# A change to a kernel

A Trainium2 kernel in Tile for eight cores. Each change is traced through the code before it is run; then its result is given, and at the end why.

## The inputs

From the reference program:

~~~python
D_MODEL = 1024
BATCH = 1
SEQ = 256
DEPTH = 2
SSM_WIDTH = D_MODEL // 4
SSM_GROUP_CH = 16
SSM_GROUPS = SSM_WIDTH // SSM_GROUP_CH
SSM_STATE = 64
RET_HEAD_DIM = 64
RET_WIDTH = D_MODEL // 2
RET_HEADS = RET_WIDTH // RET_HEAD_DIM
SB_HEAD_DIM = 64
SB_WIDTH = D_MODEL // 4
SB_HEADS = SB_WIDTH // SB_HEAD_DIM
MIX_WIDTH = SSM_WIDTH + RET_WIDTH + SB_WIDTH
IN_COLS = SSM_WIDTH + 4 * RET_WIDTH + 3 * SB_WIDTH
RET_CHUNK = 128
SB_BLOCK = 128
ROPE_BASE = 10000.0
D_FF = 64 * ((8 * D_MODEL // 3 + 63) // 64)
D_FF_EXPERT = D_FF // 4
N_EXPERTS = 8
TOP_K = 2
N_DENSE = (DEPTH + 1) // 2
N_MOE = DEPTH // 2
ALPHA = (2.0 * DEPTH) ** 0.25
BETA_INIT = (8.0 * DEPTH) ** -0.25
LN_EPS = 1e-5
kernel_name = "hybrid_s5_retention_stickbreaking_moe"
F32 = jnp.float32
HI = lax.Precision.HIGHEST
~~~

The reference program's inputs, by name, type and shape, before any split over the cores:

~~~text
x: bfloat16 [1, 256, 1024]
w_in: bfloat16 [2, 1024, 3072]
ssm_lam_re: bfloat16 [2, 16, 64]
ssm_lam_im: bfloat16 [2, 16, 64]
ssm_log_dt: bfloat16 [2, 16]
ssm_b_re: bfloat16 [2, 16, 64, 16]
ssm_b_im: bfloat16 [2, 16, 64, 16]
ssm_c_re: bfloat16 [2, 16, 16, 64]
ssm_c_im: bfloat16 [2, 16, 16, 64]
ssm_d: bfloat16 [2, 256]
ssm_glu_w: bfloat16 [2, 256, 256]
ssm_glu_b: bfloat16 [2, 256]
ssm_norm_w: bfloat16 [2, 256]
ret_gn_w: bfloat16 [2, 512]
ret_gn_b: bfloat16 [2, 512]
sb_norm_w: bfloat16 [2, 256]
w_out: bfloat16 [2, 1024, 1024]
ln_mix_w: bfloat16 [2, 1024]
ln_mix_b: bfloat16 [2, 1024]
ffn_w_gate: bfloat16 [1, 1024, 2752]
ffn_w_up: bfloat16 [1, 1024, 2752]
ffn_w_down: bfloat16 [1, 2752, 1024]
moe_router: bfloat16 [1, 1024, 8]
moe_w_gate: bfloat16 [1, 8, 1024, 688]
moe_w_up: bfloat16 [1, 8, 1024, 688]
moe_w_down: bfloat16 [1, 8, 688, 1024]
ln_ffn_w: bfloat16 [2, 1024]
ln_ffn_b: bfloat16 [2, 1024]
~~~

## The kernel

This version passes the check below. Parts that the changes do not touch are left out, as marked.

~~~python
import numpy as np
import ml_dtypes
from concourse import mybir, bass
BF = mybir.dt.bfloat16
F32 = mybir.dt.float32
I32 = mybir.dt.int32
ALU = mybir.AluOpType
AF = mybir.ActivationFunctionType
AX = mybir.AxisListType
G8 = [list(range(8))]
ALPHA = float(4.0 ** 0.25)
EPS = 1e-5
W8 = ("core_a", "core_b", "hbm")
def input_shard_spec():
    n = None
    d = {}
    for k in ("ret_gn_w", "ret_gn_b"):
        d[k] = (n, W8)
    d["sb_norm_w"] = (n, ("core_b", "hbm"))
    d["w_out"] = (n, n, W8)
    d["ffn_w_gate"] = (n, n, W8)
    d["ffn_w_up"] = (n, n, W8)
# ... lines 23 to 25 left out
    return d
C_ID, C_T, C_ONE, C_G16, C_MEAN, C_J, C_ROPE, C_TRI, C_CW = 0, 128, 384, 388, 396, 524, 652, 908, 1036
C_SEL, C_OH, C_SB, C_MASK, C_W = 1036, 1040, 1048, 1304, 1688
def consts():
    a = np.zeros((128, C_CW), np.float64)
    c = np.zeros((8, 128, C_W - C_CW), np.float64)
    p = np.arange(128)
    t = np.arange(256)
    a[:, C_ID:C_ID + 128] = np.eye(128)
    a[:, C_J:C_J + 128] = (p[:, None] % 64 == p[None, :] % 64)
    inv = 10000.0 ** (-(np.arange(32)) / 32.0)
    ang = inv[:, None] * t[None, :]
    a[:, C_ROPE:C_ROPE + 256] = np.concatenate([np.cos(ang), np.cos(ang), -np.sin(ang), np.sin(ang)], 0)
    a[:, C_T:C_T + 256] = t[None, :]
    a[:, C_TRI:C_TRI + 128] = p[:, None] < p[None, :]
    a[p, C_G16 + p // 16] = 1.0 / 64
    a[:, C_ONE] = 1.0 / 64
    a[:, C_ONE + 1] = 1.0 / 1024
    a[:, C_MEAN:C_MEAN + 128] = 1.0 / 1024
    for r in range(8):
        g = 1.0 - 2.0 ** (-5.0 - r)
        rel = t[None, :] - p[:, None]
        m = np.where(rel >= 0, g ** np.maximum(rel, 0), 0.0) * 0.125
        o = C_MASK - C_CW
        c[r, :, o:o + 256] = m
        c[r, :, o + 256:o + 384] = m[:, 0:128]
        b = r // 4
        o = C_SB - C_CW
        c[r, :, o:o + 256] = np.where(t[None, :] < b * 128 + p[:, None], 0.0, -30000.0)
        c[r, :, C_OH - C_CW + r] = 1.0
        c[r, :, C_SEL - C_CW + b] = 0.125
        c[r, :, C_SEL - C_CW + 2 + b] = 1.0
    return a.astype(ml_dtypes.bfloat16), c.astype(ml_dtypes.bfloat16)
CAP = 128
MAG = 12582912.0
TWO = float(2 * np.pi)
def tiles_of(ff):
    n = (ff + 127) // 128
    base, rem = divmod(ff, n)
    sz = [base + (1 if i < rem else 0) for i in range(n)]
    return [(sum(sz[:i]), sz[i]) for i in range(n)]
def kernel(tc, ins, outs):
    nc = tc.nc
    ca, cb = consts()
    cdram = (nc.inline_tensor(ca, name="csta_k25"), nc.inline_tensor(cb, name="cstb_k25"))
    with tc.sbuf_pool(name="sbuf", bufs=1) as sb, tc.sbuf_pool(name="work", bufs=1) as wk, \
            tc.psum_pool(name="psum", bufs=7) as pp, tc.psum_pool(name="psw", bufs=1) as pw_:
        Kernel(tc, nc, ins, outs, cdram, sb, wk, pp, pw_).run()
class Kernel:
    def __init__(self, tc, nc, ins, outs, cdram, sb, wk, pp, pw_):
        self.pw_ = pw_
        self.tc, self.nc, self.ins, self.out, self.cdram = tc, nc, ins, outs[0], cdram
        self.sb, self.wk, self.pp = sb, wk, pp
    def ps(self, dt=F32):
        if dt == F32:
            return self.pp.tile([128, 512], F32, name="ps")
        return self.pp.tile([128, 1024], BF, name="ps")
    def warm(self, n):
        for _ in range(n):
            self.nc.tensor.matmul(self.pwarm[:, 0:256], self.wz[:, 0:128], self.wz[:, 0:256], start=True, stop=True)
    def fill(self, n):
        for _ in range(n):
            if self.fq:
                self.fq.pop(0)()
            else:
                self.warm(1)
    def gate(self, ap, e=None):
        (e or self.nc.vector).memset(ap, 0.0)
    def load_w(self, l, part):
        SP, pid = self.nc.sync, self.pid
        w = self.ins["w_in"][l].rearrange("(k p) c -> p k c", p=128)
        W = self.W[l]
# ... lines 98 to 110 left out
    def load_wo(self, l):
        SP = self.nc.sync
        w = self.ins["w_out"][l]
        t = self.WO[l]
        SP.dma_start(out=t[:, 0:2, :], in_=w[0:256].rearrange("(g p) c -> p g c", p=128))
        SP.dma_start(out=t[:, 2:6, :], in_=w[256:768].rearrange("(q j) c -> q j c", j=4))
        for u in range(2):
            SP.dma_start(out=t[u * 64:(u + 1) * 64, 6:10, :], in_=w[768:1024].rearrange("(q j) c -> q j c", j=4))
    def load_gu(self, g, wg, wu):
        SP = self.nc.sync
        SP.dma_start(out=g[:, :, 0, :], in_=wg.rearrange("(k p) f -> p k f", p=128))
        SP.dma_start(out=g[:, :, 1, :], in_=wu.rearrange("(k p) f -> p k f", p=128))
    def load_dn(self, d, wd, tl_, ff):
        SP = self.nc.sync
        n = len(tl_)
        n0 = sum(1 for t in tl_ if t[1] == tl_[0][1])
        z0 = tl_[0][1]
        SP.dma_start(out=d[0:z0, 0:n0, :], in_=wd[0:z0 * n0].rearrange("(k p) d -> p k d", p=z0))
        if n0 < n:
            z1 = tl_[-1][1]
            SP.dma_start(out=d[0:z1, n0:n, :], in_=wd[z0 * n0:ff].rearrange("(k p) d -> p k d", p=z1))
    def loads(self):
        nc, sb, ins = self.nc, self.sb, self.ins
        V, S, P, T, SP = nc.vector, nc.scalar, nc.gpsimd, nc.tensor, nc.sync
        S.preload_act_table_set("exp_and_others")
        self.wz = sb.tile([128, 256], BF, name="wz")
        V.memset(self.wz[:], 0.0)
        self.ones = sb.tile([128, 128], BF, name="ones")
        P.memset(self.ones[:], 1.0)
        self.pwarm = self.pw_.tile([128, 512], F32, name="pwarm")
        xr = ins["x"][0].rearrange("(b p) d -> p b d", p=128)
        self.xin = self.wk.tile([128, 2, 1024], BF, name="xin")
        cst = self.cst = sb.tile([128, C_W], BF, name="cst")
# ... lines 144 to 150 left out
        def tl(name, shape, dt=BF):
            s[name] = sb.tile(shape, dt, name=name)
            return s[name]
        self.ident = cst[:, C_ID:C_ID + 128]
        self.W = [sb.tile([128, 8, 10, 64], BF, name=f"w{l}") for l in range(2)]
        self.WO = [sb.tile([128, 10, 128], BF, name=f"wo{l}") for l in range(2)]
        self.ft, self.mt = tiles_of(344), tiles_of(688)
        self.FG = sb.tile([128, 8, 2, 344], BF, name="fg")
        self.FD = sb.tile([128, len(self.ft), 1024], BF, name="fd")
        self.MG = sb.tile([128, 8, 2, 688], BF, name="mg")
        self.MD = sb.tile([128, len(self.mt), 1024], BF, name="md")
        self.cbrow = sb.tile([128, 512], BF, name="cbrow")
# ... lines 163 to 169 left out
        with nc.allow_non_contiguous_dma("small params"):
            ldt = tl("ldt", [128, 2])
            for g in range(2):
                S.dma_start(out=ldt[g * 64:(g + 1) * 64, :],
                            in_=ins["ssm_log_dt"][:, bass.ds(pida + 8 * g, 1)].rearrange("l o -> o l").to_broadcast([64, 2]))
            for nm, k, e, pe in (("lre", "ssm_lam_re", P, pidp), ("lim", "ssm_lam_im", S, pida)):
                t = tl(nm, [128, 2])
                for g in range(2):
                    e.dma_start(out=t[g * 64:(g + 1) * 64, :],
# ... lines 179 to 195 left out
            self.DD = sb.tile([32, 2, 32], BF, name="DD")
            self.load_w(0, (0, 1, 2))
            SP.dma_start(out=cst[:, C_CW:C_W], in_=self.cdram[1][bass.ds(pid, 1), :, :].rearrange("o p w -> (o p) w"))
            self.load_w(0, (3,))
            SP.dma_start(out=cst[:, C_MEAN:C_CW], in_=self.cdram[0][:, C_MEAN:C_CW])
            self.load_wo(0)
            SP.dma_start(out=gluw[:, 0], in_=ins["ssm_glu_w"][0].rearrange("(g p) c -> p g c", p=128))
# ... lines 203 to 214 left out
    def swap_w(self, l, j):
        V, W = self.nc.vector, self.W[l]
        V.tensor_copy(W[:, :, 5 + 2 * j, 0:32], W[:, :, 4 + 2 * j, 32:64])
        V.tensor_copy(W[:, :, 5 + 2 * j, 32:64], W[:, :, 4 + 2 * j, 0:32])
    def center_sum(self, d, tl_, m):
        n = tl_[m][1]
        if m == 0:
            self.cacc = self.wk.tile([128, 8], F32, name="cdacc")
            self.nc.vector.memset(self.cacc[:], 0.0)
        junk = self.wk.tile([128, 1024], BF, name="cdj")
        self.nc.scalar.activation(junk[0:n], d[0:n, m, :], AF.Copy, scale=1.0 / 1024, accum_out=self.cacc[0:n, m:m + 1])
    def center_sub(self, d, tl_, m):
        n = tl_[m][1]
        self.nc.vector.tensor_scalar(d[0:n, m, :], d[0:n, m, :], self.cacc[0:n, m:m + 1], None, ALU.subtract)
    def pw(self, i):
        return self.npp[:, i, :]
    def prep_phase(self):
        nc, sb, s, pw = self.nc, self.sb, self.s, self.pw
        V, S = nc.vector, nc.scalar
        self.mhalf = sb.tile([128, 8], F32, name="mhalf")
        V.memset(self.mhalf[:], -0.5)
        self.zero = sb.tile([128, 1], F32, name="zero")
        V.memset(self.zero[:], 0.0)
        self.half = sb.tile([128, 1], F32, name="half")
        V.memset(self.half[:], 0.5)
        self.eps = sb.tile([128, 1], F32, name="eps")
        V.memset(self.eps[:], EPS)
        self.hpi = sb.tile([128, 1], F32, name="hpi")
        V.memset(self.hpi[:], float(np.pi / 2))
        self.npp = sb.tile([128, 24, 2], F32, name="npp")
        self.cosT = sb.tile([128, 2, 256], BF, name="cosT")
        self.sinT = sb.tile([128, 2, 256], BF, name="sinT")
        DT, R, OM, TU, RN, FR, AB, SN, CS = range(9)
# ... lines 248 to 251 left out
        S.activation(pw(R), pw(OM), AF.Exp)
        S.preload_act_table_set("silu_and_others")
        V.scalar_tensor_tensor(pw(TU), pw(DT), float(1.0 / (2 * np.pi)), s["lim"][:], ALU.mult, ALU.mult)
        V.tensor_scalar(pw(RN), pw(TU), MAG, MAG, ALU.add, ALU.subtract)
        V.tensor_tensor(pw(FR), pw(TU), pw(RN), ALU.subtract)
        V.scalar_tensor_tensor(pw(AB), pw(FR), -1.0, pw(FR), ALU.mult, ALU.max)
    def prep_table(self, l):
        nc, sb, s, pw = self.nc, self.sb, self.s, self.pw
        V, S = nc.vector, nc.scalar
        ph = self.wk.tile([128, 260], F32, name="th")[:, 0:256]
        rn = self.wk.tile([128, 260], F32, name="ww")[:, 0:256]
        ab = self.wk.tile([128, 260], F32, name="cum")[:, 0:256]
        V.tensor_scalar(ph, self.cst[:, C_T:C_T + 256], self.npp[:, 5, l:l + 1], None, ALU.mult)
        V.tensor_scalar(rn, ph, MAG, MAG, ALU.add, ALU.subtract)
        V.tensor_tensor(ph, ph, rn, ALU.subtract)
        V.scalar_tensor_tensor(ab, ph, -1.0, ph, ALU.mult, ALU.max)
        S.activation(self.sinT[:, l], ph, AF.Sin, scale=TWO)
        S.activation(self.cosT[:, l], ab, AF.Sin, scale=-TWO, bias=self.hpi[:])
    def prep_x(self):
        nc, sb, s = self.nc, self.sb, self.s
        V, S, T = nc.vector, nc.scalar, nc.tensor
        xT = self.xT0 = self.wk.tile([128, 8, 256], BF, name="f")
        for h in range(2):
            tx = self.ps(BF)
            for kk in range(4):
                for b in range(2):
                    T.transpose(tx[:, kk * 256 + b * 128: kk * 256 + (b + 1) * 128],
                                self.xin[:, b, (h * 4 + kk) * 128:(h * 4 + kk + 1) * 128], self.ident)
            xv = xT[:, h * 4:h * 4 + 4].rearrange("p k t -> p (k t)")
            V.tensor_copy(xv[:, 0:512], tx[:, 0:512])
            S.copy(xv[:, 512:1024], tx[:, 512:1024])
    def prep_b(self):
        sb, s, T, S = self.sb, self.s, self.nc.tensor, self.nc.scalar
        tb = self.ps(BF)
        self.BB = sb.tile([32, 2, 2, 128], BF, name="BB")
        for l in range(2):
            for ri in range(2):
                T.transpose(tb[0:32, (l * 2 + ri) * 128:(l * 2 + ri + 1) * 128], s["bN"][:, l, ri], self.ident)
        self.nc.vector.tensor_copy(self.BB[:].rearrange("p a b c -> p (a b c)"), tb[0:32, 0:512])
    def prep_kappa(self):
        s, pw = self.s, self.pw
        V, S = self.nc.vector, self.nc.scalar
        R, FR, AB, SN, CS = 1, 5, 6, 7, 8
        NR, NI, DEN, KR, NKR, KI, T1, T2, T3, T4 = range(9, 19)
        S.activation(pw(SN), pw(FR), AF.Sin, scale=TWO)
        S.activation(pw(CS), pw(AB), AF.Sin, scale=-TWO, bias=self.hpi[:])
# ... lines 298 to 316 left out
    def prep_c(self):
        sb, s, T, S = self.sb, self.s, self.nc.tensor, self.nc.scalar
        self.CC = sb.tile([128, 2, 3, 32], BF, name="CC")
        self.ct = sb.tile([128, 4, 32], F32, name="ct")
        tcn = self.ps(BF)
        for l in range(2):
            for ri in range(2):
                T.transpose(tcn[:, (l * 2 + ri) * 32:(l * 2 + ri + 1) * 32], s["cN"][:, l, ri], self.ident[0:32, 0:32])
        self.tcn = tcn
    def prep_out(self, l):
        nc, sb, s, npp = self.nc, self.sb, self.s, self.npp
        P = nc.gpsimd
        KR, KI = 12, 14
        c2 = self.wk.tile([128, 2, 2, 32], F32, name="c2")
        c = self.ct[:, 2 * l:2 * l + 2]
        P.tensor_tensor(c2[:, 0], c, npp[:, KR:KR + 2, l:l + 1].to_broadcast([128, 2, 32]), ALU.mult)
        P.tensor_tensor(c2[:, 1], c, npp[:, KI:KI + 1, l:l + 1].to_broadcast([128, 2, 32]), ALU.mult)
        P.tensor_tensor(self.CC[:, l, 0], c2[:, 0, 0], c2[:, 1, 1], ALU.subtract)
        P.tensor_tensor(self.CC[:, l, 2], c2[:, 0, 1], c2[:, 1, 0], ALU.subtract)
        P.tensor_tensor(self.CC[:, l, 1], c2[:, 1, 1], c2[:, 0, 0], ALU.subtract)
    def prep_small(self):
        s, V = self.s, self.nc.vector
        V.tensor_scalar(s["gn2"][:, 0], s["gnw"][:], 0.5, None, ALU.mult)
        V.tensor_scalar(s["gn2"][:, 1], s["gnb"][:], 0.5, None, ALU.mult)
        for b in range(2):
            V.tensor_scalar(s["sbw2"][:, b], s["sbw"][:], s["sel"][0:64, 2 + b:3 + b], None, ALU.mult)
        V.tensor_scalar(s["bglb"][:], s["glb"][:], 0.5, None, ALU.mult)
        V.tensor_scalar(s["bsnw"][:], s["snw"][:], 0.5, None, ALU.mult)
        V.tensor_copy(self.lnf[:], s["lnp"][:])
    def prep_x2a(self):
        s, T = self.s, self.nc.tensor
# ... lines 348 to 353 left out
        def small():
            T.matmul(self.pbm[:, 0:32], mean, s["lnb"][:].rearrange("p a k -> p (a k)"), start=True, stop=True)
            for b in range(2):
                T.transpose(tx[:, b * 128:(b + 1) * 128], s["xoin"][:, b, :], self.ident)
        self.fq.append(small)
    def prep_x2b(self, part):
        V, sb, wk, lnf = self.nc.vector, self.sb, self.wk, self.lnf
        if part:
            V.tensor_tensor(self.xo[:], self.xo[:], self.pxm[:, 0:256], ALU.subtract)
            V.tensor_scalar(self.xc[:], self.xo[:], ALPHA, None, ALU.mult)
            return
        self.xc = wk.tile([128, 256], F32, name="xc")
        self.xw = wk.tile([128, 256], F32, name="xw")
        self.xo = wk.tile([128, 256], F32, name="xo")
        V.tensor_copy(self.xo[:], self.xop[:, 0:256])
    def prep_router(self):
        s = self.s
        V = self.nc.vector
        oh = self.wk.tile([128, 8, 8], F32, name="oh")
        V.tensor_tensor(oh[:], s["rt"][:, :, 0:8],
                        self.cst[:, C_OH:C_OH + 8].unsqueeze(1).to_broadcast([128, 8, 8]), ALU.mult)
        own = self.wk.tile([128, 8], F32, name="own")
        V.tensor_reduce(own[:], oh[:], AX.X, ALU.add)
        V.tensor_copy(s["rt"][:, :, 8:9], own[:].unsqueeze(2))
    def prep_x2c(self):
        V, sb, lnf = self.nc.vector, self.sb, self.lnf
        bm = sb.tile([128, 4], F32, name="bm")
        V.tensor_reduce(bm[:], self.pbm[:, 0:32].rearrange("p (a k) -> p a k", a=4), AX.X, ALU.add)
        self.bc = sb.tile([128, 4], F32, name="bc")
        for wh in range(2):
            V.tensor_tensor(self.bc[:, wh:4:2], lnf[:, 2 * wh + 1, :], bm[:, wh:4:2], ALU.subtract)
        V.tensor_scalar(self.bc[:], self.bc[:], ALPHA, None, ALU.mult)
    def wsum_a(self, l):
        P, t = self.nc.gpsimd, self.WO[l]
        h = self.wsh = self.wk.tile([128, 10, 64], F32, name="wsh")
        P.tensor_tensor(h[:], t[:, :, 0:64], t[:, :, 64:128], ALU.add)
        P.tensor_tensor(h[:, :, 0:32], h[:, :, 0:32], h[:, :, 32:64], ALU.add)
    def wsum_b(self, l):
        cc, P, h = self.cc, self.nc.gpsimd, self.wsh
        acc = self.wacc[l]
        n = 16
        while n >= 1:
            o = h[:, :, 0:n] if n > 1 else acc[:].unsqueeze(2)
            P.tensor_tensor(o, h[:, :, 0:n], h[:, :, n:2 * n], ALU.add)
            n //= 2
        e = self.dst[f"w{l}"]
        self.wi = cc.remote_dma_broadcast_einops(e[:], acc[:], remote_sem=self.sem[f"w{l}"], repeat="R p f -> S p R f")
    def wo_center(self, l, n=10):
        cc, V = self.cc, self.nc.vector
        e = self.dst[f"w{l}"]
        cc.wait_inc(self.sem[f"w{l}"], self.wi, acquire=[e[:]])
        tot = self.wk.tile([128, 10], F32, name="wtot")
        V.tensor_reduce(tot[:], e[:].rearrange("p r f -> p f r"), AX.X, ALU.add)
        V.tensor_scalar(tot[:], tot[:], -1.0 / 1024, None, ALU.mult)
        t = self.WO[l]
        if n < 10:
            for j in range(n, 10):
                self.nc.scalar.activation(t[:, j], t[:, j], AF.Identity, bias=tot[:, j:j + 1])
            def rest():
                V.tensor_tensor(t[:, 0:n], t[:, 0:n], tot[:, 0:n].unsqueeze(2).to_broadcast([128, n, 128]), ALU.add)
            if l == 0:
                rest()
            else:
                self.wo_rest = rest
            return
        for a, b in ((0, 2), (2, 10)):
            V.tensor_tensor(t[:, a:b], t[:, a:b], tot[:, a:b].unsqueeze(2).to_broadcast([128, b - a, 128]), ALU.add)
    def pool_rstd(self, var_ps, n, nm):
        ve = self.wk.tile([128, 4], F32, name=nm + "e")
        self.nc.vector.tensor_scalar(ve[:, 0:n], var_ps, EPS, None, ALU.add)
        rs = self.wk.tile([128, 4], F32, name=nm + "r")
        self.nc.gpsimd.tensor_tensor(rs[:, 0:n], ve[:, 0:n], self.mhalf[:, 0:n], ALU.pow)
        return rs
    def bcast(self, cols, n, m):
        T = self.nc.tensor
        p = self.ps()
        for b in range(n):
            T.matmul(p[0:m, b * 128:(b + 1) * 128], cols[:, b:b + 1].to_broadcast([128, m]), self.identf[:],
                     start=True, stop=True)
        return p
    def mixer(self, l, xT):
        nc, sb, wk, s, cst, cc = self.nc, self.sb, self.wk, self.s, self.cst, self.cc
        V, S, P, T = nc.vector, nc.scalar, nc.gpsimd, nc.tensor
        ps, ident, w = self.ps, self.ident, self.W[l]
        rope = cst[:, C_ROPE:C_ROPE + 256]
        N = 257 if l else 256
        ks = (0, 1, 2, 3, 4, 5, 6, 7) if l else (0, 1, 4, 5, 2, 3, 6, 7)
        def proj(lh, t=None, a=0, b=8, c0=0, c1=None):
            t = t or ps()
            row = l == 1 and lh >= 2
            n = c1 or (256 if row else N)
            for i in range(a, b):
                k = ks[i]
                T.matmul(t[:, c0:n], w[:, k, lh:lh + 2, :].rearrange("p s c -> p (s c)"), xT[:, k, c0:n],
                         start=(i == 0), stop=(i == 7 and not row))
            if row and b == 8:
                c = (lh - 2) * 64
                T.matmul(t[:, 0:n], self.cbrow[:, c:c + 128], self.sdr[:], start=False, stop=True)
            return t
        def projv(bs=(0, 1), t=None):
            t = t or ps()
            for b in bs:
                for i, k in enumerate(ks):
                    T.matmul(t[:, b * 128:(b + 1) * 128], xT[:, k, b * 128:(b + 1) * 128],
                             w[:, k, 8:10, :].rearrange("p s c -> p (s c)"), start=(i == 0), stop=(i == 7 and l == 0))
                if l:
                    T.matmul(t[:, b * 128:(b + 1) * 128], self.sdr[:, b * 128:(b + 1) * 128],
                             self.cbrow[:, 384:512], start=False, stop=True)
            return t
        def evict(pt, nm):
            o = wk.tile([128, 256], BF, name=nm)
            if l == 0:
                S.copy(o[:], pt[:, 0:256])
            else:
                t = wk.tile([128, 256], F32, name="evt", bufs=2)
                V.tensor_tensor(t[:], pt[:, 0:256], self.rb[:], ALU.mult)
                V.tensor_scalar(o[:], t[:], pt[:, 256:257], None, ALU.add)
            return o
        def evict_rope(pt, nm):
            o = wk.tile([128, 256], BF, name=nm)
            V.tensor_tensor(o[:], pt[:, 0:256], rope if l == 0 else self.roperb[:], ALU.mult)
            return o
        pbu = ps()
        if l == 0:
            pd = proj(0)
        else:
            pd = proj(0, None, 0, 8, 0, 128)
            proj(0, pd, 0, 8, 128)
            self.norm_finish()
        if l == 0:
            self.prep_kappa()
            self.warm(4)
            ud = evict(pd, "ud")
            V.tensor_copy(s["sel"][:], self.cst[:, C_SEL:C_SEL + 4])
            u = ud[0:32]
            for ri in range(2):
# ... lines 490 to 494 left out
        else:
            rs = self.rs
            sdc = wk.tile([128, 2], BF, name="sdc")
            P.tensor_tensor(sdc[:], self.tot[:], rs[:, 0:2], ALU.mult)
            self.roperb = wk.tile([128, 256], F32, name="roperb")
# ... lines 500 to 504 left out
            self.sdr = wk.tile([128, 256], BF, name="sdr")
# ... lines 506 to 517 left out
        bu = wk.tile([128, 2, 256], BF, name="bu")
# ... lines 519 to 525 left out
        sqt = wk.tile([128, 128], F32, name="sqt")
        sq = wk.tile([128, 128], BF, name="sq")
# ... lines 528 to 530 left out
        gth = wk.tile([64, 256], BF, name="gth")
# ... lines 532 to 534 left out
        m1 = wk.tile([128, 2, 256], BF, name="m1")
        m2 = wk.tile([128, 2, 256], BF, name="m2")
        V.tensor_tensor(m1[:], bu[:], cosl, ALU.mult)
        V.tensor_tensor(m2[:], bu[:], sinl, ALU.mult)
        wr = wk.tile([128, 2, 256], BF, name="wr")
        V.tensor_tensor(wr[:, 0], m1[:, 0], m2[:, 1], ALU.add)
        V.tensor_tensor(wr[:, 1], m1[:, 1], m2[:, 0], ALU.subtract)
        z = wk.tile([128, 2, 256], BF, name="z")
        rcol = self.npp[:, 1, l:l + 1].to_broadcast([128, 256])
        V.tensor_tensor_scan(z[:, 0], rcol, wr[:, 0], 0.0, ALU.mult, ALU.add)
        if l:
            gk = wk.tile([128, 256], BF, name="gk")
# ... lines 547 to 556 left out
        py = ps()
# ... lines 558 to 562 left out
        sv = wk.tile([128, 2, 64], BF, name="sv")
        nsum = wk.tile([128, 2], F32, name="nsum")
        rv = wk.tile([128, 2, 64], BF, name="rv")
        th = wk.tile([128, 260], F32, name="th")[:, 0:256]
        S.activation(th, pz[:, 0:256], AF.Tanh, scale=0.5)
        ww = wk.tile([128, 260], F32, name="ww")[:, 0:256]
        S.activation(ww, th, AF.Identity, scale=-0.5, bias=self.half[:])
        q1 = wk.tile([128, 2, 256], BF, name="q1")
        q2 = wk.tile([128, 2, 256], BF, name="q2")
# ... lines 572 to 583 left out
        g = wk.tile([32, 256], BF, name="g")
# ... lines 585 to 587 left out
        else:
            vv = wk.tile([128, 2, 2, 64], F32, name="vv")
            for b in range(2):
                S.activation(vv[:, b], pv3[:, b], AF.Copy, scale=rs[:, b:b + 1])
            vr = vv[:, :, 0, :]
        cum = wk.tile([128, 260], F32, name="cum")
        V.memset(cum[:, 256:257], 1.0)
        V.tensor_tensor_scan(cum[:, 0:256][:, ::-1], ww[:, ::-1], self.zero[:].to_broadcast([128, 256]), 1.0,
                             ALU.mult, ALU.add)
        A = wk.tile([128, 256], BF, name="A")
        P.tensor_tensor(A[:], cum[:, 1:257], cum[:, 0:256], ALU.subtract)
        ga = self.dst[f"g{l}"]
        ig = cc.remote_dma_broadcast_einops(ga[:], g[:].rearrange_multi_partition("(h p) f -> h p f", h=2),
                                            remote_sem=self.sem[f"g{l}"], repeat="R h p f -> S (R p) h f")
        ins = self.ins
        if l == 0:
            self.gate(self.FG[0:1, 0, 0, 0:1], P)
            self.load_gu(self.FG, ins["ffn_w_gate"][0], ins["ffn_w_up"][0])
        else:
            self.gate(self.MD[0:1, 0, 0:1], P)
            self.load_dn(self.MD, ins["moe_w_down"][0, 0], self.mt, 688)
        if l == 0:
            V.tensor_copy(self.identf[:], ident)
            self.prep_small()
        if l == 0:
            self.wsum_b(0)
        if l == 0:
            self.prep_x2a()
        else:
            self.residual_mm(xT)
        tk = evict_rope(pk, "tk")
        self.fill(4)
        pk2 = ps()
        T.matmul(pk2[:, 0:256], cst[:, C_J:C_J + 128], tk[:], start=True, stop=True)
        tq = evict_rope(pq, "tq")
        V.tensor_reduce(nsum[:], vr, AX.X, ALU.add, negate=True)
        V.scalar_tensor_tensor(rv[:], nsum[:].unsqueeze(2).to_broadcast([128, 2, 64]), 1.0 / 64, vr, ALU.mult, ALU.add)
        rk = wk.tile([128, 256], BF, name="rk")
        S.copy(rk[:], pk2[:, 0:256])
        S.copy(sv[:], pv3[:, :, 1, :] if l == 0 else vv[:, :, 1, :])
        sg = wk.tile([64, 256], F32, name="sg")
        pat = ps(BF)
        for b in range(2):
            T.transpose(pat[:, b * 128:(b + 1) * 128], A[:, b * 128:(b + 1) * 128], ident)
        aT = wk.tile([128, 256], BF, name="aT")
        S.copy(aT[:], pat[:, 0:256])
        self.fill(2)
        psc = ps()
        T.matmul(psc[:, 0:256], rk[:, 0:128], tq[:], start=True, stop=True)
        T.matmul(psc[:, 256:384], rk[:, 128:256], tq[:, 128:256], start=True, stop=True)
        sc = wk.tile([128, 384], BF, name="sc")
        V.tensor_tensor(sc[:], psc[:, 0:384], cst[:, C_MASK:C_MASK + 384], ALU.mult)
        V.scalar_tensor_tensor(sg[:], gth[:], 1.0, gk[0:64], ALU.add, ALU.mult)
        self.fill(3)
        po = ps()
        T.matmul(po[0:64, 0:256], rv[:, 0], sc[:, 0:256], start=True, stop=False)
        T.matmul(po[0:64, 128:256], rv[:, 1], sc[:, 256:384], start=False, stop=True)
        osq = wk.tile([64, 256], BF, name="osq")
        S.activation(osq[:], po[0:64, 0:256], AF.Square)
        sgb = wk.tile([64, 256], F32, name="sgb")
# ... lines 648 to 651 left out
        bsq = wk.tile([64, 128], BF, name="bsq")
        S.activation(bsq[:], pob[0:64, 0:128], AF.Square)
        pvar = ps()
        for b in range(2):
            T.matmul(pvar[:, b:b + 1], osq[:, b * 128:(b + 1) * 128], cst[0:64, C_ONE:C_ONE + 1],
                     start=True, stop=True)
        T.matmul(pvar[:, 2:3], bsq[:], cst[0:64, C_ONE:C_ONE + 1], start=True, stop=True)
        self.fill(3)
        rsr = self.pool_rstd(pvar[:, 0:3], 3, "rs")
        ow = wk.tile([64, 256], F32, name="ow")
        V.scalar_tensor_tensor(ow[:], sg[:], s["gn2"][:, 0, l:l + 1], po[0:64, 0:256], ALU.mult, ALU.mult)
        if l:
            self.residual_v(0)
            self.residual_v(1)
        else:
            self.prep_x2b(0)
        ob = wk.tile([64, 2, 128], F32, name="ob")
        for b in range(2):
            S.activation(ob[:, b], pob[0:64, 0:128], AF.Copy, scale=s["sbw2"][:, b, l:l + 1])
        cc.wait_inc(self.sem[f"g{l}"], ig, acquire=[ga[:]])
        pg = ps()
        for m in range(2):
            for h in range(2):
                T.matmul(pg[:, m * 256:(m + 1) * 256], s["gluw"][:, l, h, m * 128:(m + 1) * 128], ga[:, h],
                         start=(h == 0), stop=(h == 1))
        gt = wk.tile([128, 2, 256], BF, name="gt")
        so = wk.tile([128, 2, 256], BF, name="so")
        ssq = wk.tile([128, 2, 256], BF, name="ssq")
        for m in range(2):
            S.activation(gt[:, m], pg[:, m * 256:(m + 1) * 256], AF.Tanh, scale=0.5, bias=s["bglb"][:, l, m:m + 1])
        S.preload_act_table_set("sqrt_and_others")
        prs = self.bcast(rsr, 3, 64)
        pv2 = ps()
        yr = wk.tile([64, 256], BF, name="yr")
        yt = wk.tile([64, 256], F32, name="yt")
        yb = wk.tile([64, 256], BF, name="yb")
        for m in range(2):
            V.scalar_tensor_tensor(so[:, m], gt[:, m], 1.0, ga[:, m], ALU.add, ALU.mult)
            V.tensor_tensor(ssq[:, m], so[:, m], so[:, m], ALU.mult)
            if m == 0:
                V.tensor_tensor(yt[:], ow[:], prs[0:64, 0:256], ALU.mult)
                P.tensor_tensor(yr[:], yt[:], sgb[:], ALU.add)
            self.fill(2)
            for b in range(2):
                T.matmul(pv2[:, (b * 2 + m) * 8:(b * 2 + m) * 8 + 8], ssq[:, m, b * 128:(b + 1) * 128],
                         cst[:, C_G16:C_G16 + 8], start=True, stop=True)
        self.fill(8)
        V.tensor_tensor(yb[:].rearrange("p (b t) -> p b t", b=2), ob[:],
                        prs[0:64, 256:384].unsqueeze(1).to_broadcast([64, 2, 128]), ALU.mult)
        ra, ba = self.dst[f"r{l}"], self.dst[f"b{l}"]
        ir = []
# ... lines 703 to 711 left out
        sd = wk.tile([128, 32], F32, name="sd")
        S.activation(sd[:], pv2[:, 0:32], AF.Sqrt, bias=self.eps[:])
        if l == 0:
            self.wo_center(0, 4)
        S.preload_act_table_set("silu_and_others")
        if l:
            for i in range(2):
                self.center_sum(self.MD, self.mt, i)
        ry = wk.tile([128, 32], F32, name="ry")
        V.reciprocal(ry[:], sd[:])
        rx = wk.tile([128, 32, 16], BF, name="rx")
        V.tensor_copy(rx[:], ry[:].unsqueeze(2).to_broadcast([128, 32, 16]))
        if l == 0:
            self.prep_x2b(1)
            self.prep_out(1)
            for i in range(3):
                P.tensor_copy(self.dst[f"x{i}"][:, :, 256:257], s["lnb"][:, i, :].unsqueeze(2))
        prg = ps()
        for m in range(2):
            for b in range(2):
                T.matmul(prg[:, m * 256 + b * 128:m * 256 + (b + 1) * 128],
                         rx[:, (b * 2 + m) * 8:(b * 2 + m) * 8 + 8].rearrange("p a c -> p (a c)"), ident,
                         start=True, stop=True)
        ys = wk.tile([128, 2, 256], BF, name="ys")
        for m in range(2):
            V.scalar_tensor_tensor(ys[:, m], so[:, m], s["bsnw"][:, l, m:m + 1], prg[:, m * 256:(m + 1) * 256],
# ... lines 738 to 749 left out
        for m in range(2):
            for h in range(2):
                T.matmul(pm[h][:, 0:128], wo[:, m], ys[:, m, hv[h]], start=False, stop=False)
        for h in range(2):
            for j in range(4):
                T.matmul(pm[h][:, 0:128], wo[:, 6 + j], ba[:, j, hv[h]], start=False, stop=(j == 3))
        return [p[:, 0:128] for p in pm]
    def ln(self, mm, i, warm=16):
        nc, sb, wk, s, cst, cc = self.nc, self.sb, self.wk, self.s, self.cst, self.cc
        V, S, P, T = nc.vector, nc.scalar, nc.gpsimd, nc.tensor
        l, wh = i // 2, i % 2
        lw = self.lnf[:, 2 * wh, l:l + 1]
        last = i == 3
        sx = wk.tile([128, 256], BF, name="sx")
        so = wk.tile([128, 2, 128], BF, name="sfo")
        r = wk.tile([128, 256], F32, name="lr")
        r2 = wk.tile([128, 256], BF, name="lr2")
        pst = self.ps()
        hv = [slice(h * 128, h * 128 + 128) for h in range(2)]
        xt = self.dst["fin" if last else f"x{i}"]
        ix = 0
        def resid(h):
            V.tensor_tensor(r[:, hv[h]], mm[h], self.xc[:, hv[h]], ALU.add)
            S.activation(r2[:, hv[h]], r[:, hv[h]], AF.Square)
        for h in range(2):
            V.scalar_tensor_tensor(sx[:, hv[h]], mm[h], lw, self.xw[:, hv[h]], ALU.mult, ALU.add)
            if last:
                pt = self.ps(BF)
                T.transpose(pt[:, 0:128], sx[:, hv[h]], self.ident)
            else:
                ix = cc.remote_dma_broadcast_einops(xt[:, :, hv[h]], sx[:, hv[h]],
                                                    remote_sem=self.sem[f"x{i}2" if h else f"x{i}"],
                                                    repeat="R p f -> S p R f")
            if wh:
                resid(h)
            if last:
                V.tensor_copy(so[:, h], pt[:, 0:128])
                if h == 0:
                    ix = cc.remote_dma_broadcast_einops(xt[:, :, 0, :], so[:, 0], remote_sem=self.sem["fin"],
                                                        repeat="R p f -> S p R f")
        if not wh:
# ... lines 791 to 794 left out
        if i == 2:
            pt = self.ps(BF)
            for b in range(2):
                T.transpose(pt[:, b * 128:(b + 1) * 128], sx[:, hv[b]], self.ident)
            V.tensor_copy(so[:].rearrange("p b f -> p (b f)"), pt[:, 0:256])
        self.warm((2, 3, 0, 0)[i])
        for b in range(2):
            T.matmul(pst[:, b:b + 1], r2[:, hv[b]], cst[:, C_ONE + 1:C_ONE + 2], start=True, stop=True)
        st = wk.tile([128, 2], F32, name="lst")
# ... lines 804 to 844 left out
    def norm_finish(self, rows=True):
        ix, i0, xt, sta, last, r, i = self.lnx
        cc, wk = self.cc, self.wk
        V, S = self.nc.vector, self.nc.scalar
        cc.wait_inc(self.sem[f"s{i}"], i0, acquire=[sta[:]])
        tot = wk.tile([128, 2], F32, name="ltot")
        V.tensor_reduce(tot[:], sta[:].rearrange("p r f -> p f r"), AX.X, ALU.add)
        self.rs = wk.tile([128, 4], F32, name="lrsr")
# ... lines 853 to 865 left out
    def norm_rows(self):
        pb = self.bcast(self.rs, 2, 128)
        self.rb = self.wk.tile([128, 256], F32, name="rb")
        self.nc.scalar.copy(self.rb[:], pb[:, 0:256])
    def fill_ffn0(self, m):
        if m == 0:
            for f in self.late:
                f()
        if m == 2:
            self.swap_w(1, 0)
            self.swap_w(1, 1)
    def fill_a2a(self, a):
        nc, sb, s = self.nc, self.sb, self.s
        V, S, T = nc.vector, nc.scalar, nc.tensor
        if a == 0:
            self.pcb = self.ps()
        pc = self.pcb
        for k in range(a, a + 4):
            T.matmul(pc[:, 0:512], s["lnb"][:, 1, k:k + 1].to_broadcast([128, 128]),
                     self.W[1][:, k, 2:10, :].rearrange("p s c -> p (s c)"), start=(k == 0), stop=(k == 7))
        if a:
            S.copy(self.cbrow[0:1], pc[0:1, 0:512])
    def fill_ln0(self):
        sb, s = self.sb, self.s
        S, T = self.nc.scalar, self.nc.tensor
# ... lines 891 to 894 left out
        self.cbr = sb.tile([128, 9], F32, name="cbr")
# ... lines 896 to 902 left out
    def residual_mm(self, xt):
        T, cst = self.nc.tensor, self.cst
        self.pres = self.ps()
        self.fq = [lambda k=k: T.matmul(self.pres[:, 0:256], cst[:, C_MEAN:C_MEAN + 128], xt[:, k, 0:256],
                                        start=(k == 0), stop=(k == 7)) for k in range(8)]
    def residual_v(self, part):
        wk, V = self.wk, self.nc.vector
        i = self.lni
        l, wh = i // 2, i % 2
        n = i + 1
        if part == 0:
            t = self.rt1 = wk.tile([128, 256], F32, name="rt1")
            V.scalar_tensor_tensor(t[:], self.r[:], self.lnf[:, 2 * wh, l:l + 1], self.pres[:, 0:256], ALU.mult, ALU.subtract)
            return
        t = self.rt1
        if part == 1:
            V.tensor_tensor(t[:], t[:], self.rb[:], ALU.mult)
            return
        self.xc = wk.tile([128, 256], F32, name="xc")
        self.xw = wk.tile([128, 256], F32, name="xw")
        V.tensor_scalar(self.xc[:], t[:], ALPHA, self.bc[:, i:i + 1], ALU.mult, ALU.add)
        V.tensor_scalar(self.xw[:], self.xc[:], self.lnf[:, 2 * (n % 2), n // 2:n // 2 + 1], None, ALU.mult)
    def ffn(self, xt, gu, dn, tl_, between=None):
        nc, sb, wk, cc = self.nc, self.sb, self.wk, self.cc
        V, S, P, T = nc.vector, nc.scalar, nc.gpsimd, nc.tensor
        ps = self.ps
        hs = []
        nt = len(tl_)
        for m, (off, n) in enumerate(tl_):
# ... lines 932 to 944 left out
            cb = wk.tile([128, 1], F32, name="fcb", bufs=2)
            V.tensor_copy(cb[0:n], pgu[0][0:n, 256:257])
            tg = wk.tile([128, 256], F32, name="ftg", bufs=2)
            V.tensor_tensor(tg[0:n], pgu[0][0:n, 0:256], rb[0:n], ALU.mult)
            sg = wk.tile([128, 256], F32, name="fsg", bufs=2)
            S.activation(sg[0:n], tg[0:n], AF.Silu, bias=cb[0:n])
            tu = wk.tile([128, 256], F32, name="ftu", bufs=2)
            V.tensor_tensor(tu[0:n], pgu[1][0:n, 0:256], rb[0:n], ALU.mult)
            h = wk.tile([128, 256], BF, name=f"h{m}")
# ... lines 954 to 957 left out
        f = wk.tile([128, 2, 8, 128], BF, name="f")
        pf = [ps() for _ in range(4)]
        def down(m, p):
            h, n = hs[m]
            for j in range(4):
                o = (p % 2) * 4 + j
                T.matmul(pf[p][:, j * 128:j * 128 + 128], dn[0:n, m, o * 128:(o + 1) * 128],
                         h[0:n, (p // 2) * 128:(p // 2) * 128 + 128], start=(m == 0 and j == 0), stop=(m == nt - 1),
                         skip_group_check=True)
# ... lines 967 to 974 left out
    def take(self, f, pf, p):
        o = (p % 2) * 4
        (self.nc.scalar.copy if p % 2 else self.nc.vector.tensor_copy)(
            f[:, p // 2, o:o + 4].rearrange("p a t -> p (a t)"), pf[p][:, :])
    def moe(self, xt):
        nc, sb, wk, cc, s, cst = self.nc, self.sb, self.wk, self.cc, self.s, self.cst
        V, S, P, T = nc.vector, nc.scalar, nc.gpsimd, nc.tensor
        gu, dn, tl_, ps = self.MG, self.MD, self.mt, self.ps
# ... lines 983 to 986 left out
        def dense(i, a, b, c0=128, c1=257):
            for k in range(a, b):
                T.matmul(pgu[i][0:n0, c0:c1], gu[:, k, i, 0:n0], xt[:, k, c0:c1], start=(k == 0), stop=(k == 7))
# ... lines 990 to 995 left out
        rs = self.rs
        lg = wk.tile([128, 2, 9], F32, name="lg")
        mx = wk.tile([128, 2, 8], F32, name="mx")
# ... lines 999 to 1003 left out
        ge = wk.tile([128, 2], BF, name="ge")
# ... lines 1005 to 1014 left out
        xn = wk.tile([128, 2, 1024], BF, name="xin")
# ... lines 1016 to 1019 left out
        slot = wk.tile([128, 2], F32, name="slot")
        V.scalar_tensor_tensor(slot[:], pp[:, 0:2], 1.0, ge[:], ALU.add, ALU.mult)
        iota = cst[:, C_T + 1:C_T + 1 + CAP]
        def onehot(sl, nm):
            o = wk.tile([128, 2, CAP], BF, name=nm)
            for b in range(2):
                V.tensor_scalar(o[:, b], iota, sl[:, b:b + 1], None, ALU.is_equal)
            return o
        s1 = onehot(slot, "s1")
        sm = wk.tile([128, 2], F32, name="sm")
        V.tensor_tensor(sm[:], mx[:, :, 0], mx[:, :, 1], ALU.add)
        dl = wk.tile([128, 2], F32, name="dl")
        V.scalar_tensor_tensor(dl[:], lo, 2.0, sm[:], ALU.mult, ALU.subtract)
        th = wk.tile([128, 2], F32, name="rth")
        S.activation(th[:], dl[:], AF.Tanh, scale=0.5)
        cnt = wk.tile([128, 1], I32, name="cnt")
        V.tensor_copy(cnt[0:1], pp[0:1, 2:3])
        def scaled(sl, nm):
            o = wk.tile([128, 2, CAP], BF, name=nm)
            for b in range(2):
                V.tensor_scalar(o[:, b], iota, sl[:, b:b + 1], gf[:, b:b + 1], ALU.is_equal, ALU.mult)
            return o
        def gather(o, banks, xg):
            for h in range(2):
                for k in range(4):
                    for b in range(2):
                        c = (h * 4 + k) * 128
                        T.matmul(banks[h][:, k * 128:k * 128 + CAP], xn[:, b, c:c + 128], o[:, b],
                                 start=(k == 0 and b == 0), stop=(b == 1), skip_group_check=True)
                (S.copy if h else V.tensor_copy)(
                    xg[:, h * 4:h * 4 + 4, 0:CAP],
                    banks[h][:, :].rearrange("p (k c) -> p k c", k=4)[:, :, 0:CAP])
        def spread(o, bank, nm):
            t = wk.tile([128, 256], BF, name=nm)
            for b in range(2):
                T.matmul(bank[0:CAP, b * 128:(b + 1) * 128], o[:, b], self.ident, start=True, stop=True)
            S.copy(t[0:CAP], bank[0:CAP, 0:256])
            return t
        def hidden(m, xg, bank, nm):
# ... lines 1059 to 1063 left out
            sg = wk.tile([128, CAP], F32, name="csg", bufs=2)
            cb = wk.tile([128, 1], F32, name="ccb", bufs=2)
            S.copy(cb[0:n], bank[0:n, CAP:CAP + 1])
            S.activation(sg[0:n], bank[0:n, 0:CAP], AF.Silu, bias=cb[0:n])
            h = wk.tile([128, CAP], BF, name=f"{nm}{m}")
# ... lines 1069 to 1071 left out
        def down(hs, banks, nm):
            o2 = wk.tile([128, 1024], BF, name=nm)
            for h, (c, w) in enumerate(((0, 512), (512, 256), (768, 256))):
                for m in range(1, nt):
                    n = tl_[m][1]
                    T.matmul(banks[h][0:CAP, 0:w], hs[m - 1][0:n], dn[0:n, m, c:c + w],
                             start=(m == 1), stop=(m == nt - 1))
                (S.copy if h == 1 else V.tensor_copy)(o2[0:CAP, c:c + w], banks[h][0:CAP, 0:w])
            return o2
        def place(o2, t, p):
            h, q, js = p
            for j in js:
                o = q * 4 + j
                T.matmul(pf[h * 2 + q][:, j * 128:j * 128 + 128], o2[0:CAP, o * 128:(o + 1) * 128],
                         t[0:CAP, h * 128:h * 128 + 128], start=False, stop=True, skip_group_check=True)
        xg = wk.tile([128, 8, 136], BF, name="xg")
# ... lines 1088 to 1093 left out
        gf = wk.tile([128, 2], F32, name="gf")
        V.tensor_tensor(gf[:], th[:], ge[:], ALU.mult)
        gt = wk.tile([128, 2], BF, name="gtc")
        V.tensor_copy(gt[:], gf[:])
        cb = wk.tile([128, 1], F32, name="fcb", bufs=2)
        V.tensor_copy(cb[0:n0], pgu[0][0:n0, 256:257])
        tg = wk.tile([128, 256], F32, name="ftg", bufs=2)
        V.tensor_tensor(tg[0:n0], pgu[0][0:n0, 0:256], rb[0:n0], ALU.mult)
        sg = wk.tile([128, 256], F32, name="fsg", bufs=2)
        S.activation(sg[0:n0], tg[0:n0], AF.Silu, bias=cb[0:n0])
        tu = wk.tile([128, 256], F32, name="ftu", bufs=2)
# ... lines 1105 to 1111 left out
        for m in range(1, nt):
            hs.append(hidden(m, xg, cw[(m - 1) % 3], "hc"))
            if m == 1:
# ... lines 1115 to 1117 left out
                gb = wk.tile([128, 256], F32, name="gb")
                S.copy(gb[:], pgb[:, 0:256])
                P.tensor_tensor(sg[0:n0], sg[0:n0], gb[0:n0], ALU.mult)
            if m == 2:
                h0 = wk.tile([128, 256], BF, name="h0")
# ... lines 1123 to 1133 left out
        with self.tc.If(v > CAP, preferred_fallthrough_block=True):
            slot2 = wk.tile([128, 2], F32, name="slot2")
# ... lines 1136 to 1138 left out
            xg2 = wk.tile([128, 8, 136], BF, name="xg2")
# ... lines 1140 to 1148 left out
        f = wk.tile([128, 2, 8, 128], BF, name="f")
# ... lines 1150 to 1157 left out
    def exchange(self, xt, f, nm, moe):
        wk, cc = self.wk, self.cc
        S, T = self.nc.scalar, self.nc.tensor
        ps = self.ps
# ... lines 1162 to 1183 left out
    def router_mm(self, xt, pl, b):
        for k in range(8):
            self.nc.tensor.matmul(pl[:, b * 16:b * 16 + 9], xt[:, k, b * 128:(b + 1) * 128], self.s["rt"][:, k],
                                  start=(k == 0), stop=(k == 7))
    def run(self):
        tc, nc, sb, wk = self.tc, self.nc, self.sb, self.wk
        V, S, P, T, SP = nc.vector, nc.scalar, nc.gpsimd, nc.tensor, nc.sync
        ins = self.ins
        self.dst = d = {}
        for l in range(2):
            d[f"w{l}"] = sb.tile([128, 8, 10], F32, name=f"dw{l}")
            d[f"g{l}"] = sb.tile([128, 2, 256], BF, name=f"dg{l}")
            d[f"r{l}"] = sb.tile([128, 4, 256], BF, name=f"dr{l}")
            d[f"b{l}"] = sb.tile([128, 4, 256], BF, name=f"db{l}")
        for i in range(4):
            if i < 3:
                d[f"x{i}"] = sb.tile([128, 8, 258], BF, name=f"dx{i}")
            d[f"s{i}"] = sb.tile([128, 8, 2], F32, name=f"ds{i}")
        for k in ("fd", "fm"):
            d[k] = sb.tile([128, 2, 8, 128], BF, name="d" + k)
        d["t2"] = sb.tile([128, 8, 2, 128], BF, name="dt2")
        d["fin"] = sb.tile([128, 8, 2, 128], BF, name="dfin")
        self.bfin = sb.tile([128, 1024], BF, name="bfin")
        names = list(d)
        with tc.manual_schedule():
            self.loads()
            s = self.s
            for nm, shp in (("bglb", [128, 2, 2]), ("bsnw", [128, 2, 2]), ("gn2", [64, 2, 2]), ("sbw2", [64, 2, 2]),
                            ("sel", [128, 4])):
                s[nm] = sb.tile(shp, F32, name=nm)
            self.lnf = sb.tile([128, 4, 2], F32, name="lnf")
            self.identf = sb.tile([128, 128], F32, name="identf")
            self.wacc = [sb.tile([128, 10], F32, name=f"wacc{l}") for l in range(2)]
            with tc.collective(replica_groups=G8,
                               shared_outs=[d[k][:, :, 0:256] if k[0] == "x" else d[k][:] for k in names],
                               sems=len(names) + 6) as cc:
                self.cc = cc
                self.sem = dict(zip(names + ["fd2", "fm2", "fin2", "x02", "x12", "x22"], cc.sems))
                self.warm(14)
                self.prep_phase()
                mm = self.mixer(0, self.xT0)
                xt = self.ln(mm, 0)
                mm = self.ffn(xt, self.FG, self.FD, self.ft, between=self.fill_ffn0)
                xt = self.ln(mm, 1)
                mm = self.mixer(1, xt)
                xt = self.ln(mm, 2)
                mm = self.moe(xt)
                fin = self.ln(mm, 3)
                self.norm_finish()
                rs = self.rs
                yy = wk.tile([128, 2, 8, 128], BF, name="f")
                yoo = wk.tile([128, 2, 1024], BF, name="xin")
                bf = self.bfin
                V.tensor_scalar(yy[:, 0], fin[:, :, 0, :], rs[:, 0:1], None, ALU.mult)
                V.tensor_tensor(yoo[:, 0], yy[:, 0].rearrange("p r f -> p (r f)"), bf[:], ALU.add)
                S.activation(yy[:, 1, 4:8], fin[:, 4:8, 1, :], AF.Copy, scale=rs[:, 1:2])
                V.tensor_scalar(yy[:, 1, 0:4], fin[:, 0:4, 1, :], rs[:, 1:2], None, ALU.mult)
                for c in range(2):
                    V.tensor_tensor(yoo[:, 1, c * 512:c * 512 + 512], yy[:, 1, c * 4:c * 4 + 4].rearrange("p r f -> p (r f)"),
                                    bf[:, c * 512:c * 512 + 512], ALU.add)
            SP.dma_start(out=self.out[0][0:128, :], in_=yoo[:, 0])
            S.dma_start(out=self.out[0][128:256, 0:512], in_=yoo[:, 1, 0:512])
            SP.dma_start(out=self.out[0][128:256, 512:1024], in_=yoo[:, 1, 512:1024])
~~~

## The check

Each version is built for the chip and then run in the instruction-level simulator with its race detector on. The run must end, and the outputs must be finite and agree with the reference within bounds. A version can fail by a data race, a semaphore race, a deadlock, NaN or inf, wrong values, a read of memory that it has not written, or a refusal by the build. The simulator fills memory that was never written with NaN and refuses most reads of bytes that still belong to an earlier tile. Tile gives a tile its slot at its first write; tiles of one tag take their slots in the order in which the code first writes them, while other ready work may be reordered; a deadlock over slots is found when the kernel is built. The race detector takes semaphore waits and drains, with what follows from them, as order. Queue order serves between TensorE's matmuls and transposes, except in the row-tile case below; on another engine it does not order a compute instruction's write after an earlier compute instruction's read, whatever the distance. It also counts as data races, when nothing orders them, two engines on one PSUM bank and 32-partition quadrant, reads included; two matmuls from different row tiles of one tiling mode into one bank and quadrant; and two Pool instructions in which different Q7 cores both read or both write the same 16 partitions, the cores being counted from each operand's start partition. A wait on an engine's compute instruction covers its earlier compute instructions. Most reads of SBUF or PSUM bytes last written under another tensor's name are refused, padding included.

## Change 1, to the kernel above

~~~diff
--- before.py
+++ after.py
@@ -67,7 +67,7 @@
 def kernel(tc, ins, outs):
     nc = tc.nc
     ca, cb = consts()
-    cdram = (nc.inline_tensor(ca, name="csta_k25"), nc.inline_tensor(cb, name="cstb_k25"))
+    cdram = (nc.inline_tensor(ca, name="csta_k26"), nc.inline_tensor(cb, name="cstb_k26"))
     with tc.sbuf_pool(name="sbuf", bufs=1) as sb, tc.sbuf_pool(name="work", bufs=1) as wk, \
             tc.psum_pool(name="psum", bufs=7) as pp, tc.psum_pool(name="psw", bufs=1) as pw_:
         Kernel(tc, nc, ins, outs, cdram, sb, wk, pp, pw_).run()
@@ -421,14 +421,14 @@
     def pool_rstd(self, var_ps, n, nm):
         ve = self.wk.tile([128, 4], F32, name=nm + "e")
         self.nc.vector.tensor_scalar(ve[:, 0:n], var_ps, EPS, None, ALU.add)
-        rs = self.wk.tile([128, 4], F32, name=nm + "r")
+        rs = self.wk.tile([128, 4], BF, name=nm + "r")
         self.nc.gpsimd.tensor_tensor(rs[:, 0:n], ve[:, 0:n], self.mhalf[:, 0:n], ALU.pow)
         return rs
-    def bcast(self, cols, n, m):
+    def bcast(self, cols, n, m, idn=None):
         T = self.nc.tensor
         p = self.ps()
         for b in range(n):
-            T.matmul(p[0:m, b * 128:(b + 1) * 128], cols[:, b:b + 1].to_broadcast([128, m]), self.identf[:],
+            T.matmul(p[0:m, b * 128:(b + 1) * 128], cols[:, b:b + 1].to_broadcast([128, m]), self.identf[:] if idn is None else idn,
                      start=True, stop=True)
         return p
     def mixer(self, l, xT):
@@ -680,22 +680,22 @@
         for m in range(2):
             S.activation(gt[:, m], pg[:, m * 256:(m + 1) * 256], AF.Tanh, scale=0.5, bias=s["bglb"][:, l, m:m + 1])
         S.preload_act_table_set("sqrt_and_others")
-        prs = self.bcast(rsr, 3, 64)
+        prs = self.bcast(rsr, 3, 64, ident)
         pv2 = ps()
         yr = wk.tile([64, 256], BF, name="yr")
         yt = wk.tile([64, 256], F32, name="yt")
         yb = wk.tile([64, 256], BF, name="yb")
         for m in range(2):
-            V.scalar_tensor_tensor(so[:, m], gt[:, m], 1.0, ga[:, m], ALU.add, ALU.mult)
-            V.tensor_tensor(ssq[:, m], so[:, m], so[:, m], ALU.mult)
             if m == 0:
                 V.tensor_tensor(yt[:], ow[:], prs[0:64, 0:256], ALU.mult)
                 P.tensor_tensor(yr[:], yt[:], sgb[:], ALU.add)
+            V.scalar_tensor_tensor(so[:, m], gt[:, m], 1.0, ga[:, m], ALU.add, ALU.mult)
+            V.tensor_tensor(ssq[:, m], so[:, m], so[:, m], ALU.mult)
             self.fill(2)
             for b in range(2):
                 T.matmul(pv2[:, (b * 2 + m) * 8:(b * 2 + m) * 8 + 8], ssq[:, m, b * 128:(b + 1) * 128],
                          cst[:, C_G16:C_G16 + 8], start=True, stop=True)
-        self.fill(8)
+        self.fill(5)
         V.tensor_tensor(yb[:].rearrange("p (b t) -> p b t", b=2), ob[:],
                         prs[0:64, 256:384].unsqueeze(1).to_broadcast([64, 2, 128]), ALU.mult)
         ra, ba = self.dst[f"r{l}"], self.dst[f"b{l}"]
@@ -717,10 +717,9 @@
         if l:
             for i in range(2):
                 self.center_sum(self.MD, self.mt, i)
-        ry = wk.tile([128, 32], F32, name="ry")
-        V.reciprocal(ry[:], sd[:])
-        rx = wk.tile([128, 32, 16], BF, name="rx")
-        V.tensor_copy(rx[:], ry[:].unsqueeze(2).to_broadcast([128, 32, 16]))
+        ry = wk.tile([128, 32], BF, name="ry")
+        with nc.allow_low_precision(reason="matmul operand, rounded once"):
+            V.reciprocal(ry[:], sd[:])
         if l == 0:
             self.prep_x2b(1)
             self.prep_out(1)
@@ -730,7 +729,7 @@
         for m in range(2):
             for b in range(2):
                 T.matmul(prg[:, m * 256 + b * 128:m * 256 + (b + 1) * 128],
-                         rx[:, (b * 2 + m) * 8:(b * 2 + m) * 8 + 8].rearrange("p a c -> p (a c)"), ident,
+                         ry[:, (b * 2 + m) * 8:(b * 2 + m) * 8 + 8].unsqueeze(2).to_broadcast([128, 8, 16]), ident,
                          start=True, stop=True)
         ys = wk.tile([128, 2, 256], BF, name="ys")
         for m in range(2):
~~~

### Trace

1. The hunks, in order.
 - `kernel`: the inline constants are renamed `csta_k26` and `cstb_k26`.
 - `pool_rstd`: tile `nm + "r"` ([128,4], work pool) goes from F32 to BF.
 - `bcast`: new parameter `idn`, used as the moving operand when given, else `self.identf[:]`.
 - `mixer`, first part: `prs` is built with `ident`; the `yt`/`yr` pair moves ahead of `so`/`ssq` within trip m == 0.
 - `mixer`: `fill(8)` becomes `fill(5)`.
 - `mixer`: `ry` ([128,32]) becomes BF, written inside `allow_low_precision`; tile `rx` ([128,32,16] BF) and its copy go.
 - `mixer`: the stationary operand of the four `prg` matmuls becomes a broadcast view of `ry`, [128,8,16].

2. The rename. `cdram` is a pair indexed by position, as in `self.cdram[1][bass.ds(pid, 1), :, :]` and `self.cdram[0][:, C_MEAN:C_CW]`. No printed line uses the tensor's name. The contents from `consts()` are unchanged.

3. `rs` in BF. The writer is `nc.gpsimd.tensor_tensor(rs[:, 0:n], ve[:, 0:n], self.mhalf[:, 0:n], ALU.pow)`: F32 inputs, BF output, all in SBUF, start partition 0. Is such a mixed-type write on this engine legal? `P.tensor_tensor(A[:], cum[:, 1:257], cum[:, 0:256], ALU.subtract)` has the same type pattern: F32 inputs and a BF tile out. The Trainium skill's GPSIMD page bars PSUM operands, and none is present, since `ve` was made by Vector from `pvar`. No printed line shows whether the builder's low-precision check covers a power; it is an elementwise result, not an accumulation, so this is a small residual risk.

4. Who reads that tile? In the mixer, `rsr` is read only by `self.bcast(rsr, 3, 64, ident)` in printed lines. n = 3 columns are written and columns 0, 1 and 2 are read; column 3 stays unwritten and unread. The normalisation path has its own `wk.tile([128, 4], F32, name="lrsr")`, a different tag and still F32. Most of `norm_finish` is left out and is not judged.

5. Types in `bcast`. In the mixer the stationary is `rsr[:, b:b+1].to_broadcast([128, 64])` in BF and the moving operand `ident` is BF, so they agree. In `norm_rows`, `self.bcast(self.rs, 2, 128)` leaves `idn` as None, so F32 columns meet F32 `identf`. Neither call mixes an F32 with a BF operand. `identf` keeps its writer `V.tensor_copy(self.identf[:], ident)` at l == 0, ahead of the first `norm_rows`.

6. What do the `prs` matmuls compute? For b = 0, out[j, t] = sum over p of rsr[p, 0] * ident[p, t] = rsr[t, 0], for j in 0..63. Trip 1 writes columns 128:256, trip 2 columns 256:384. The readers take `prs[0:64, 0:256]` and `prs[0:64, 256:384]`, all written. Rounding to BF costs at most about 0.4 per cent relative, on a factor whose products end in BF `yr` and `yb` anyway. That is near the noise already in those tiles, so wrong values from here look unlikely.

7. Moving `yt` first. Vector now issues, for m = 0: `yt` (reads `ow`, `prs`), `so`, `ssq`. For m = 1: `so`, `ssq`. Can Vector now wait on `prs` while `prs` waits on a Vector instruction behind it? The `prs` matmuls need `rsr` (Pool, from `ve`, Vector, earlier), `ident`, and a PSUM slot. The two Vector instructions that moved behind `yt` are `so` and `ssq`; they read `gt`, `ga` and `so`, all SBUF, so they release no PSUM slot. Earlier PSUM users such as `ow`, `ob` and `gt` precede `yt` in both versions. No cycle arises.

8. Slot order in PSUM. The tag `ps` sees first writes pg, prs, pv2 as before. `pv2` is first written after `ssq` of m = 0, which is behind `yt`, whose `prs` lies earlier on the Tensor queue. Trip m = 0 writes pv2 columns 0:8 and 16:24, trip m = 1 columns 8:16 and 24:32, so 32 columns are complete before `sd`. The `prs` tile is still released by `yb`, later than `yt`.

9. Does Pool run into trouble? Its `yr` reads `yt` and `sgb`, writes `yr` and starts at partition 0, as do the `pow` before it and `prep_out` after it. Cores therefore own the same partitions in all of them, and Tile adds the wait on `yt`. The `yr` tile is sent from left-out lines that follow it in both versions.

10. `fill(5)`. Could queued work be dropped? For l = 1, `residual_mm` queues 8 matmuls; fills 4 + 2 + 3 = 9 empty it before `residual_v(0)`. For l = 0, `prep_x2a` is partly left out, but it ends with `self.fq.append(small)`, whose `tx` transposes appear to be what `prep_x2b(0)` reads as `self.xop`. That read comes after 4 + 2 + 3 + 3 = 12 printed fill steps, so `small`, last in the queue, must already have run in the passing version, and those 12 are unchanged. What remains of the later fills is `warm(1)` on `pwarm`, which no printed line reads. Three fewer of those change only timing.

11. `ry`. `V.reciprocal(ry[:], sd[:])` reads F32 SBUF and writes BF SBUF; the context wraps exactly the instruction a precision check would question. Before, `ry` in F32 was rounded when copied to `rx`. Now the single rounding happens at the reciprocal. The two values agree.

12. The new stationary view. For b = 1, m = 0 it is `ry[:, 16:24].unsqueeze(2).to_broadcast([128, 8, 16])`: 8 elements of step 1, then 16 of step 0, giving 128 columns in the order a*16 + c. The old `rx` slice merged to the same order. The last trip, m = 1, b = 1, reads `ry[:, 24:32]`; the range 0:32 is fully written. Output column group m*256 + b*128 is unchanged, and `prg` row a*16 + c gets ry[t, group a].

13. Is a three-dimensional, step-0 stationary legal? The skill's SBUF page takes partitions from dim 0 alone and gives later dims step/count pairs; dim 0 here is 128 rows of step one row. Step-0 stationaries occur already, as in `s["lnb"][:, 1, k:k + 1].to_broadcast([128, 128])`. The extra dim leaves M at 8 * 16 = 128, matching the output's 128 partitions. A builder that insisted on a two-dimensional stationary would be the one objection, and no printed line shows it.

14. Removed `rx`: its only printed reader was the `prg` matmul. The Tensor engine now depends on the reciprocal through `ry`, a wait that Tile creates. SBUF use falls: `rx` took 1024 bytes per partition.

15. Weighing. No certain fault was met. The riskiest new access is the `prg` stationary read of `ry` through a broadcast, closed by `V.reciprocal(ry[:], sd[:])`, which writes all 32 columns in BF first. A build refusal of that view or of the BF power comes next in likelihood, and then accuracy. The forecast is a pass.

Verdict before the run: it passes the check (chance of passing: 88 in 100).

### Result

The version was refused by the build.

~~~text
AssertionError: matmul: the stationary operand (lhsT) lowers to [[32, 128], [1, 8], [0, 16]], which must be a [K, M] pattern with exactly one free dimension (got 3 dims including the partition dim); slice or rearrange lhsT so its free dims merge (the compiler back end: "RHS AP can only have one free dimension")
~~~

## Trying a fix

The build refuses a `prg` matmul for its stationary. Row step 32 over 128 partitions is the row of `ry`, [128, 32]; [1, 8] is the eight-column slice and [0, 16] the repeat added by `.unsqueeze(2).to_broadcast([128, 8, 16])`. Merging them would need the outer step to be 16 * 0 = 0, but it is 1, so two free dimensions remain where one is allowed. Step 13 named this objection and discounted it: its precedent, a single column of `lnb`, has only one free dimension of step 0. The old `rx` held the 16 copies in memory, so its steps 16 and 1 merged. A repair can store the copies. Repeating `sd` as the input of the reciprocal does so in one Vector instruction, keeping the copy removed and the rounding single. Other printed broadcast stationaries, in `bcast` and `fill_a2a`, repeat one column and are sound.

~~~diff
--- before.py
+++ after.py
@@ -718,7 +718,7 @@
             for i in range(2):
                 self.center_sum(self.MD, self.mt, i)
-        ry = wk.tile([128, 32], BF, name="ry")
+        ry = wk.tile([128, 32, 16], BF, name="ry")
         with nc.allow_low_precision(reason="matmul operand, rounded once"):
-            V.reciprocal(ry[:], sd[:])
+            V.reciprocal(ry[:], sd[:].unsqueeze(2).to_broadcast([128, 32, 16]))
         if l == 0:
             self.prep_x2b(1)
@@ -730,5 +730,5 @@
             for b in range(2):
                 T.matmul(prg[:, m * 256 + b * 128:m * 256 + (b + 1) * 128],
-                         ry[:, (b * 2 + m) * 8:(b * 2 + m) * 8 + 8].unsqueeze(2).to_broadcast([128, 8, 16]), ident,
+                         ry[:, (b * 2 + m) * 8:(b * 2 + m) * 8 + 8].rearrange("p a c -> p (a c)"), ident,
                          start=True, stop=True)
         ys = wk.tile([128, 2, 256], BF, name="ys")
~~~

Each slice of `ry` now has strides 16 and 1 and merges to 128 elements of step 1. The reciprocal writes all 512 values before the matmuls read them. `ry` takes 1024 bytes per partition, as `rx` did, so space should hold. The BF power and the BF reciprocal were traced before the refused matmul, so they look accepted. The new risk is a reciprocal that rejects a step-0 input; a lesser one is a fault later in the build or run. Chance of passing: 88 in 100.

The patched version passed the check.

The run confirms that the dense `ry` is accepted as the stationary and that the reciprocal accepts a step-0 input; the patched version was not run on a chip. The patch cures the fault and adds no wait. It gives up most of the space that step 14 counted as saved: `ry` now holds 1024 bytes per partition, against 64 in change 1 and 1152 for `ry` and `rx` together before it. The reciprocal now covers 512 elements instead of 32. The separate copy stays removed. The printed code shows no other place to mend. No run tested the other hunks alone.

## Why change 1 failed

The deciding rule, exactly one free dimension for the stationary operand, comes from the message. Before the change the operand was a slice of the dense tile `rx`, whose steps 16 and 1 meet the merging condition, since 1 * 16 = 16; `rearrange("p a c -> p (a c)")` therefore gave one run of 128. Removing `rx` and its copy removed the expansion that made the operand legal.

On a chip. The build refuses this version, so no program exists and nothing reaches a chip.

The trace in hindsight. Step 13 went wrong. It asked the right question, then let the view through on the strength of a view with one free dim, [0, 128]. That shows that step 0 is allowed and says nothing of two free dims. The step dropped its own objection because no printed line showed such a rule. The printed code hinted at it: the removed line flattened `rx` with `rearrange("p a c -> p (a c)")`, `proj` flattens its weights with `rearrange("p s c -> p (s c)")`, and the `rx` copy paid for a full expansion of the very same broadcast. Writing out the pattern of the new view and testing whether its free dims merge would have settled the step.

Step 12 is right that the 128 columns have the old order, but order does not make the dims merge. Step 15 ranked this refusal next in likelihood and still forecast a pass. The patched version keeps that order with the copies stored in `ry`.

To carry over. When a change gives a matmul a new view as its stationary operand, such as a broadcast in place of a stored copy, write out the view's [step, count] pairs and check that the free dims merge into one; a step-0 dim inside a step-1 dim does not.
